# A change to a kernel

A Trainium2 kernel in raw Bass. Each change is traced through the code before it is run; then its result is given, and at the end why.

## The inputs

From the reference program:

~~~python
D_MODEL = 1024
BATCH = 1
SEQ = 512
DEPTH = 2
GRID_W = 64
CTX_LEN = 256
HEAD_DIM = 64
ROPE_BASE = 10000.0
EPS = 1e-6
NEG_INF = -1e30
ATTN_SCALE = HEAD_DIM ** -0.5
Q_BLOCK = 128
CHUNK = 128
A_GROUPS = 4
A_GROUP_DIM = 128
A_WIDTH = A_GROUPS * A_GROUP_DIM
B_HEADS = 4
B_QK_WIDTH = 2 * B_HEADS * HEAD_DIM
B_V_DIM = 2 * HEAD_DIM
B_V_WIDTH = B_HEADS * B_V_DIM
KV_START = 2 * A_WIDTH + B_QK_WIDTH
EVEN_IN = 2 * A_WIDTH + 2 * B_QK_WIDTH + B_V_WIDTH
EVEN_OUT = A_WIDTH + B_V_WIDTH
C_HEADS = 16
C_KV_HEADS = 4
C_GROUP = C_HEADS // C_KV_HEADS
WINDOW = 128
C_Q_WIDTH = C_HEADS * HEAD_DIM
C_KV_WIDTH = C_KV_HEADS * HEAD_DIM
C_IN = C_Q_WIDTH + 2 * C_KV_WIDTH
FFN_HIDDEN = ((8 * D_MODEL + 3 * 256 - 1) // (3 * 256)) * 256
N_EVEN = (DEPTH + 1) // 2
N_ODD = DEPTH // 2
ALPHA = (2 * DEPTH) ** 0.25
BETA = (8 * DEPTH) ** -0.25
LN_EPS = 1e-6
D_FF = ((math.ceil(8 * D_MODEL / 3) + 255) // 256) * 256
RWKV_HEAD = 64
D_A = 3 * D_MODEL // 4
H_A = D_A // RWKV_HEAD
def setup_inputs(seed=0):
    out = dict(first_inputs(seed))
    for name, value in second_inputs(seed + 1).items():
        if name != "x":
            out[name + "_2"] = value
    return out
def setup_inputs(seed=0):
    import zlib
    import numpy as np
    out = dict(_drawn_inputs(seed))
    spreads = {}
    factors = {'norm1_g': 8.0,
     'norm2_g': 6.718,
     'sgu_b': 3.604,
     'diff_lq1': 200.0,
     'diff_lk1': 4.423,
     'diff_lq2': 4.447,
     'diff_subln_g': 8.0,
     'odd_sink': 8.0,
     'final_g': 2.812,
     'ctx_2': 14.806,
     'ada_b_2': 5.44,
     'ev_w2_2': 8.0,
     'ev_a0_2': 8.0,
     'ev_a2_2': 6.339,
     'ev_k_k_2': 170.932,
     'ev_k_a_2': 6.936,
     'ev_r_k_2': 3.054,
     'ev_lnx_g_2': 200.0,
     'ev_lnx_b_2': 200.0,
     'ev_pool_scale_2': 37.187,
     'od_rpb_2': 64.0}
    for name, (base, spread) in spreads.items():
        noise = np.random.default_rng([zlib.crc32(name.encode()), seed]).standard_normal(out[name].shape)
        drawn = base * np.exp(spread * noise) if base else spread * noise
        out[name] = __import__('jax').numpy.asarray(drawn.astype(out[name].dtype))
    for name, factor in factors.items():
        out[name] = (out[name] * factor).astype(out[name].dtype)
    return out
~~~

## The kernel

This version passes the check below. Parts that the changes do not touch are left out, as marked.

~~~python
import math
from contextlib import ExitStack
import concourse.bass as bass
from concourse import mybir
F32 = mybir.dt.float32
F32R = mybir.dt.float32r
ALU = mybir.AluOpType
ACT = mybir.ActivationFunctionType
AX = mybir.AxisListType
P = 128
D = 1024
KC = D // P
# ... lines 13 to 18 left out
HALF = FC // 2
SIDE = 4
RING = 4
SLOT = HALF * P
EPS = 1e-6
GN_EPS = 64e-5
ALPHA = 4 ** 0.25
# ... lines 26 to 28 left out
NCH = TOK // RC
# ... lines 30 to 32 left out
HUGE = 3.0e38
# ... lines 34 to 43 left out
PAIRCOL = {n: c for c, n in enumerate(["mu0r", "mu0k", "mu0v", "mu1r", "mu1k", "mu1v", "w0_0", "w0_1", "a0_0", "a0_1",
# ... lines 45 to 47 left out
NROWS = 784
class Stage:
# ... lines 50 to 61 left out
    def sem(self, name):
        s = self.k.nc.alloc_semaphore(f"{self.name}_{self.k.stage_no}_{name}", num=self.ids.pop(0))
        self.mine.append(s)
        return s
    def sb(self, name, shape, dtype=F32):
        return self.k.tmp.enter_context(self.k.nc.sbuf_tensor(f"{self.name}_{self.k.stage_no}_{name}", shape, dtype))
# ... lines 68 to 75 left out
class Feed:
    def __init__(self, k, plan, ring, name):
        self.plan, self.at = plan, 0
        self.ring = ring
        self.landed = [k.nc.alloc_semaphore(f"{name}_landed{s}") for s in range(RING)]
# ... lines 81 to 83 left out
        for _, n, pattern in plan:
# ... lines 85 to 88 left out
        _, _, pattern = self.plan[stage]
        slot = pattern[j][0]
        before = self.base[stage][slot] + sum(1 for e in pattern[:j] if e[0] == slot)
        return slot, before, sum(1 for e in pattern if e[0] == slot)
    def issue(self, sp, stage, i, ahead=None, only=None):
        for j, (slot, src, mul, off) in enumerate(self.plan[stage][2]):
# ... lines 95 to 119 left out
    def wait(self, pe, i, j):
        slot, before, per = self.count(self.at, j)
        pe.wait_ge(self.landed[slot], 16 * per * i + 16 * (before + 1))
        return slot
# ... lines 124 to 126 left out
        slot, before, per = self.count(self.at, j)
        eng.wait_ge(self.used[slot], per * i + before + 1)
class Split:
    def __init__(self, k, st, slots, width=KC * P):
        self.k, self.slots = k, slots
        self.high = st.sb("high", [P, slots, width], F32R)
        self.low = st.sb("low", [P, slots, width], F32R)
        self.products, self.high_ready = st.sem("products"), st.sem("high_ready")
    def start(self, pe):
        pe.sem_inc(self.products, self.slots)
    def entry(self, i, j, base):
        return len(self.k.feed.plan[self.k.feed.at][2]) * i + base + j
    def write_high(self, act, i, j, base=0):
        feed = self.k.feed
        slot, before, per = feed.count(feed.at, j)
        w = feed.plan[feed.at][2][j][1].shape[2]
        act.wait_ge(feed.landed[slot], 16 * per * i + 16 * (before + 1))
        act.wait_ge(self.products, self.entry(i, j, base) + 1)
        act.activation(self.high[:, j % self.slots, 0:w], feed.ring[:, slot, 0:w], ACT.Copy).then_inc(self.high_ready, 1)
    def write_low(self, pool, i, j, base=0):
        feed = self.k.feed
        slot, before, per = feed.count(feed.at, j)
        w = feed.plan[feed.at][2][j][1].shape[2]
        pool.wait_ge(self.high_ready, self.entry(i, j, base) + 1)
        pool.tensor_tensor(self.low[:, j % self.slots, 0:w], feed.ring[:, slot, 0:w],
                           self.high[:, j % self.slots, 0:w].bitcast(F32), ALU.subtract).then_inc(feed.used[slot], 1)
    def wait(self, pe, i, j):
        feed = self.k.feed
        slot, before, per = feed.count(feed.at, j)
        pe.wait_ge(feed.used[slot], per * i + before + 1)
        return j % self.slots
    def wait_done(self, eng, i, j, base=0):
        eng.wait_ge(self.products, self.entry(i, j, base) + 1 + self.slots)
    def products_of(self, pe, dst, weights, values, first=True, last=True):
        pairs = ((0, 0), (0, 1), (1, 0))
        for n, (a, b) in enumerate(pairs):
            mm = pe.matmul(dst, weights[a], values[b], start=first and n == 0, stop=last and n == 2)
        return mm
class ModulationProducts:
# ... lines 166 to 168 left out
        self.pick4, self.pick = st.sb("mod_pick4", [P, 4, 2]), st.sb("mod_pick", [P, 2])
# ... lines 170 to 174 left out
    def scalar(self, act):
        act.wait_ge(self.zeroed, 1)
        for s, name in enumerate(self.names):
            ins = act.activation(self.vec[:, :, s], col(self.k, name, 0, KC), ACT.Silu)
        ins.then_inc(self.vec_ready, 1)
    def vector(self, dve):
        dve.memset(self.vec[:, :, :], 0.0).then_inc(self.zeroed, 1)
        dve.wait_ge(self.pick_landed, 16)
        for q in (0, 2):
            dve.tensor_tensor(self.pick4[:, q, :], self.pick4[:, q, :], self.pick4[:, q + 1, :], ALU.add)
        dve.drain()
        dve.tensor_tensor(self.pick[:, :], self.pick4[:, 0, :], self.pick4[:, 2, :], ALU.add).then_inc(self.pick_ready, 1)
# ... lines 187 to 191 left out
class SideModulation:
# ... lines 193 to 195 left out
        self.products = ModulationProducts(k, st, names)
        self.rows = st.sb("side_rows", [P, 512])
        self.rows_copied, self.turned = st.sem("side_rows_copied"), st.sem("side_turned")
        self.bank, self.acc = k.ps[:, 6, 0:2 * 48], k.ps[:, 7, :]
    def accumulate(self, pe, i, group):
        side = self.k.side
        if isinstance(group, int) and group == 0:
            pe.wait_ge(self.products.vec_ready, 1)
        else:
            pe.wait_ge(self.rows_copied, group)
        for j in range(4):
            slot = side.wait(pe, i, j)
# ... lines 208 to 210 left out
    def copy(self, dve, i, group):
# ... lines 212 to 214 left out
        dve.tensor_copy(self.rows[:, :], self.acc).then_inc(self.rows_copied, 1)
    def turn(self, pe, group):
        pe.wait_ge(self.rows_copied, group + 1)
        if isinstance(group, int) and group == 0:
            pe.wait_ge(self.products.pick_ready, 1)
# ... lines 220 to 224 left out
        both = self.bank.rearrange("p (n s) -> p n s", s=2)
        for s in range(2):
            dve.tensor_tensor(self.k.mod_next[:, :, s], both[:, :, s], bias, ALU.add)
def spans(tokens):
    return [(0, LAT, 0), (LAT, TOK, 1)] if tokens == TOK else [(0, LAT, 0)]
class K:
    pass
def program(nc, io, out):
# ... lines 233 to 236 left out
    with ExitStack() as ctx:
        def sb(name, shape):
            return ctx.enter_context(nc.sbuf_tensor(name, shape, F32))
        k.h = sb("h", [P, KC, TOK])
# ... lines 241 to 247 stand in the diff
        k.setup_sem = nc.alloc_semaphore("setup_sem")
        k.out_sem = nc.alloc_semaphore("out_sem")
# ... lines 250 to 254 left out
        k.feed = Feed(k, weight_plan(io), k.ring, "weights")
# ... lines 256 to 305 left out
    def __init__(self, k, split, mo_tokens, qkv=None, lora=False):
        self.k, self.split, self.mo_tokens, self.qkv, self.lora = k, split, mo_tokens, qkv, lora
# ... lines 308 to 333 left out
    k.split = split
    k.hn = (new("hn_high", F32R), new("hn_low", F32R)) if split else new("hn", F32)
# ... lines 336 to 373 left out
def col(k, name, at=0, n=1):
# ... lines 375 to 378 left out
def load_inputs(k):
    with Stage(k, "load") as st:
# ... lines 381 to 385 left out
            sp.wait_ge(k.setup_sem, 32)
# ... lines 387 to 392 stand in the diff
    with Stage(k, "store") as st:
# ... lines 394 to 397 left out
def modulation(k, c, cc, bias, layer):
    feed = k.feed
    GROUPS = 12
    with ExitStack() as k.tmp, Stage(k, "modulation") as st:
        products = ModulationProducts(k, st, (c, cc))
        rows = st.sb("rows", [P, 2, 512])
        rows_copied, turned, group_read = st.sem("rows_copied"), st.sem("turned"), st.sem("group_read")
        acc, outs = k.ps[:, 0:2, :], k.ps[:, 2, 0:2 * 48]
        norm = rms_stream(k, st, TOK, "mixer", 0, bank=5, r=3)
        loaded = st.sem("stream_loaded")
        sums = StreamSums(k, st, TOK, 5, loaded, 0, [norm.sq[:, c, :] for c in range(4)])
# ... lines 409 to 423 left out
        def _(pe):
# ... lines 425 to 429 left out
            pe.wait_ge(products.vec_ready, 1)
            for g in range(GROUPS):
                if g >= 2:
                    pe.wait_ge(rows_copied, g - 1)
                for j in range(RING):
                    slot = feed.wait(pe, g, j)
# ... lines 436 to 438 left out
                if g == 1:
                    pe.wait_ge(products.pick_ready, 1)
# ... lines 441 to 444 left out
                elif g == KC + 1:
# ... lines 446 to 448 left out
        def _(dve):
            products.vector(dve)
            for g in range(GROUPS):
                feed.wait_done(dve, g, RING - 1)
                if g >= 2:
# ... lines 454 to 460 stand in the diff
            both = outs.rearrange("p (n s) -> p n s", s=2)
# ... lines 462 to 464 left out
def pad_bias(k, sp, zeros):
    sp.dma_start(k.padded.rearrange("(p r) c -> p r c", p=120),
                 zeros[0:120, 0:PADW].unsqueeze(1).to_broadcast([120, 2, PADW])).then_inc(k.bias_sem, 16)
# ... lines 468 to 480 left out
        mm = pe.matmul(k.ps[32 * i:32 * i + 32, bank, 0:q], k.ones[:, 0:32], values[:, q * i:q * (i + 1)], start=first, stop=last)
    return mm
class StreamSums:
    def __init__(self, k, st, tokens, bank, updated, base, squares=None):
        self.k, self.tokens, self.bank, self.updated, self.base, self.sq = k, tokens, bank, updated, base, squares
# ... lines 486 to 491 left out
    def tensor(self, pe, c):
        if self.sq:
            pe.wait_ge(self.squared, c + 1)
            values = self.sq[c % len(self.sq)]
        else:
            pe.wait_ge(self.updated, self.base + c + 1)
            values = self.k.h[:, c, 0:self.tokens]
        quarter_sums(self.k, pe, self.bank, values, self.tokens // 4, c == 0, c == KC - 1).then_inc(self.summed, 1)
# ... lines 500 to 514 stand in the diff
        return self.k.ps[:, bank, 0:self.q]
    def split(self, dve):
        dve.drain()
        dve.tensor_scalar(self.high[:, :], self.factor[:, :], 1.0, None, ALU.mult)
        dve.drain()
# ... lines 520 to 530 stand in the diff
class NormedStream:
    def __init__(self, k, st, tokens, scale_at, shift_at, gain, offset=None, kept=False, context=False, by_columns=False,
                 squares=None, root_stays=False, rooted=False, bank=6, r=2):
        self.rooted = rooted
        self.k, self.tokens, self.normed = k, tokens, LAT if context else tokens
        self.scale_at, self.shift_at, self.gain, self.offset = scale_at, shift_at, gain, offset
        self.kept, self.context, self.by_columns = kept, context, by_columns
        self.sums = None if rooted else TokenSums(k, st, self.normed)
        self.sq = st.sb("norm_sq", [P, 4, TOK]) if squares is None else squares
        self.gains, self.shifts = st.sb("norm_gains", [P, KC, 2]), st.sb("norm_shifts", [P, KC, 2])
        self.bank, self.root = bank, region(k, r, self.normed)
        self.squared, self.summed = st.sem("norm_squared"), st.sem("norm_summed")
        self.var_ready, self.root_ready = st.sem("norm_var_ready"), st.sem("norm_root_ready")
        self.split_ready, self.spread, self.scaled = st.sem("norm_root_split"), st.sem("norm_root_spread"), st.sem("norm_stream_scaled")
        self.high_ready, self.low_ready, self.low_pool = st.sem("norm_stream_high"), st.sem("norm_stream_low"), st.sem("norm_low_pool")
# ... lines 546 to 558 left out
    def wait(self, pe, c):
        if c in self.by_pool:
            pe.wait_ge(self.low_pool, self.by_pool.index(c) + 1)
        else:
            pe.wait_ge(self.low_ready, c + 1 - sum(1 for e in self.by_pool if e < c))
    def after_split(self, pool):
        pool.wait_ge(self.split_ready, 1)
    def gpsimd(self, pool, only=None):
        k, n = self.k, self.tokens
        for c in self.by_pool if only is None else (only,):
            pool.wait_ge(self.high_ready, c + 1)
            pool.tensor_tensor(k.hn[1][:, c, 0:n], self.sq[:, c % 4, 0:n], k.hn[0][:, c, 0:n].bitcast(F32),
                               ALU.subtract).then_inc(self.low_pool, 1)
    def tensor(self, pe):
        n = self.normed
        if self.offset is not None:
            pe.wait_ge(self.mean_split, 1)
            self.sums.spread(pe, self.root).then_inc(self.mean_spread, 1)
            for c in range(KC):
                pe.wait_ge(self.squared, c + 1)
                self.sums.add(pe, self.bank, self.sq[:, c % 4, 0:n], c == 0, c == KC - 1).then_inc(self.summed, 1)
        pe.wait_ge(self.split_ready, 1)
        self.sums.spread(pe, self.root).then_inc(self.spread, 1)
    def squares(self, act):
        n = self.normed
        for c in range(KC):
            act.wait_ge(self.centred, c + 1)
            if c >= 4:
                act.wait_ge(self.summed, c - 3)
            act.activation(self.sq[:, c % 4, 0:n], self.k.h[:, c, 0:n], ACT.Square).then_inc(self.squared, 1)
    def scalar(self, act):
        if self.offset is not None:
            self.squares(act)
        self.roots(act)
    def roots(self, act):
        act.wait_ge(self.var_ready, 1)
        act.activation(self.sums.factor[:, :], self.sums.factor[:, :], ACT.Sqrt).then_inc(self.root_ready, 1)
    def high(self, act, chunks=range(KC)):
        k = self.k
        for c in chunks:
# ... lines 599 to 601 left out
            for a, b, s in spans(self.tokens):
                src = self.sq[:, self.slot(c), a:b]
                dst = self.sq[:, 2 + c % 2, a:b] if self.by_columns else src if c in self.by_pool else k.hn[0][:, c, a:b]
# ... lines 605 to 608 left out
                for to, part in pieces:
                    ins = act.activation(to, part, ACT.Identity, bias=self.shifts[:, c, s:s + 1])
            if self.by_columns or c in self.by_pool:
                act.drain()
                slot = 2 + c % 2 if self.by_columns else c % 4
                ins = act.activation(k.hn[0][:, c, 0:self.tokens], self.sq[:, slot, 0:self.tokens], ACT.Copy)
            ins.then_inc(self.high_ready, 1)
    def slot(self, c):
        return c % 2 if self.by_columns else c % 4
    def low(self, dve, c):
        k = self.k
        dve.wait_ge(self.high_ready, c + 1)
# ... lines 621 to 625 left out
        for a, b, s in spans(self.tokens):
            ins = dve.scalar_tensor_tensor(out=k.hn[1][:, c, a:b], in0=self.sq[:, c % 4, a:b], scalar=self.shifts[:, c, s:s + 1],
                                           in1=k.hn[0][:, c, a:b].bitcast(F32), op0=ALU.add, op1=ALU.subtract)
        ins.then_inc(self.low_ready, 1)
    def scale(self, dve, c):
        if c - 4 in self.by_pool:
            dve.wait_ge(self.low_pool, self.by_pool.index(c - 4) + 1)
        elif c >= 4 and self.by_pool:
            dve.drain()
        for a, b, s in spans(self.tokens):
            dst, src, gain = self.sq[:, self.slot(c), a:b], self.k.h[:, c, a:b], self.gains[:, c, s:s + 1]
            if b > self.normed:
                ins = dve.tensor_scalar(dst, src, gain, None, ALU.mult)
            else:
                ins = dve.scalar_tensor_tensor(out=dst, in0=src, scalar=gain, in1=self.root[:, a:b], op0=ALU.mult, op1=ALU.mult)
# ... lines 641 to 666 stand in the diff
    def prepare(self, dve):
        k = self.k
        for s in range(2):
            scale = k.mod[:, self.scale_at * KC:(self.scale_at + 1) * KC, s]
            if s and self.context:
                dve.tensor_scalar(self.gains[:, :, s], scale, 1.0, None, ALU.add)
            else:
                dve.scalar_tensor_tensor(out=self.gains[:, :, s], in0=scale, scalar=1.0, in1=self.gain, op0=ALU.add, op1=ALU.mult)
            if self.offset is not None:
                dve.scalar_tensor_tensor(out=self.shifts[:, :, s], in0=scale, scalar=1.0, in1=self.offset, op0=ALU.add, op1=ALU.mult)
        shift = k.mod[:, self.shift_at * KC:(self.shift_at + 1) * KC, :]
        if self.offset is not None:
            dve.drain()
            dve.tensor_tensor(self.shifts[:, :, :], self.shifts[:, :, :], shift, ALU.add)
        else:
            dve.tensor_copy(self.shifts[:, :, :], shift)
        if self.kept:
            dve.tensor_scalar(self.keeps[:, 0, :], self.gain, ALPHA, None, ALU.mult)
            if self.offset is not None:
                dve.tensor_scalar(self.keeps[:, 1, :], self.offset, ALPHA, None, ALU.mult)
# ... lines 687 to 701 left out
    def keep(self, dve):
# ... lines 703 to 707 left out
        if self.context:
            ins = dve.tensor_scalar(k.h[:, :, n:TOK], k.h[:, :, n:TOK], ALPHA, None, ALU.mult)
        for c in range(KC if self.offset is not None else 0):
            ins = dve.tensor_scalar(k.h[:, c, 0:n], k.h[:, c, 0:n], self.keeps[:, 1, c:c + 1], None, ALU.add)
        ins.then_inc(self.keep_done, 1)
# ... lines 713 to 717 left out
    scale_at, shift_at = (1, 0) if which == "mixer" else (4, 3)
    return NormedStream(k, st, tokens, scale_at, shift_at, col(k, "ln_g", n * KC, KC), col(k, "ln_b", n * KC, KC), kept=True, **more)
# ... lines 720 to 737 stand in the diff
        sq = st.sb("sq", [P, 4, TOK])
        mean_split, mean_spread, centred = st.sem("mean_split"), st.sem("mean_spread"), st.sem("centred")
        squared, summed, var_ready, root_ready = st.sem("squared"), st.sem("summed"), st.sem("var_ready"), st.sem("root_ready")
# ... lines 741 to 747 left out
        def _(pe):
# ... lines 749 to 752 left out
                sums.add(pe, 1, sq[:, c % 4, 0:tokens], c == 0, c == KC - 1).then_inc(summed, 1)
            pe.wait_ge(split_ready, 1)
            sums.spread(pe, rstd).then_inc(spread, 1)
        @st.block.scalar
        def _(act):
            for c in range(KC):
                act.wait_ge(centred, c + 1)
                if c >= 4:
                    act.wait_ge(summed, c - 3)
                act.activation(sq[:, c % 4, 0:tokens], k.h[:, c, 0:tokens], ACT.Square).then_inc(squared, 1)
            act.wait_ge(var_ready, 1)
            act.activation(sums.factor[:, :], sums.factor[:, :], ACT.Sqrt).then_inc(root_ready, 1)
            for c in range(KC):
                act.wait_ge(scaled, c + 1)
# ... lines 767 to 780 stand in the diff
            dve.wait_ge(spread, 1)
            for c in range(KC):
                dve.tensor_tensor(k.h[:, c, 0:tokens], k.h[:, c, 0:tokens], rstd, ALU.mult).then_inc(scaled, 1)
def tile_products(k, pe, i, j, dst, src, tokens, split=None, chunks=range(KC), first=True, last=True):
    slot = split.wait(pe, i, j) if split else k.feed.wait(pe, i, j)
    for a, b, _ in spans(tokens):
        for n, c in enumerate(chunks):
            lo, hi = first and n == 0, last and n == len(chunks) - 1
            cols = slice(n * P, (n + 1) * P)
# ... lines 790 to 794 left out
    if split:
        mm.then_inc(split.products, 1)
    else:
        k.feed.done(mm, j)
def token_products(k, pe, i, j, dst, src, tokens, split):
    slot = split.wait(pe, i, j)
    for t in range(tokens // P):
        ts = slice(t * P, (t + 1) * P)
        for c in range(KC):
            cols = slice(c * P, (c + 1) * P)
            mm = split.products_of(pe, dst[:, ts], (src[0][:, c, ts], src[1][:, c, ts]),
                                   (split.high[:, slot, cols], split.low[:, slot, cols]), c == 0, c == KC - 1)
    mm.then_inc(split.products, 1)
def wide_token_products(k, pe, dst, src, t, slots, split):
    ts = slice(t * P, (t + 1) * P)
    for c in range(KC):
        cols = slice(c * P, (c + 1) * P)
        mm = split.products_of(pe, dst, (src[0][:, c, ts], src[1][:, c, ts]),
                               (split.high[:, slots, cols], split.low[:, slots, cols]), c == 0, c == KC - 1)
# ... lines 814 to 820 stand in the diff
        sq = st.sb("sq", [P, 2, tokens]) if squares else None
        sums = StreamSums(k, st, tokens, 6, updated, 0, [sq[:, 0, :], sq[:, 1, :]] if squares else None)
# ... lines 823 to 828 left out
        def _(pool):
            st.clear_last(pool)
            with pool.Fori(0, 2) as i:
                for j in range(4):
                    split.write_low(pool, i, j)
        @st.block.scalar
        def _(act):
            split.write_high(act, 0, 0)
            for c in range(KC):
# ... lines 838 to 843 stand in the diff
                if squares:
                    sums.scalar(act, n)
        @st.block.tensor
        def _(pe):
            split.start(pe)
            split.wait(pe, 0, 0)
            for c in range(KC):
                pe.wait_ge(low_ready, c + 1)
                for a, b, _ in spans(tokens):
                    mm = split.products_of(pe, region(k, 0)[:, a:b], (split.high[:, 0, c * P:(c + 1) * P], split.low[:, 0, c * P:(c + 1) * P]),
                                           (mixed[0][:, c, a:b], mixed[1][:, c, a:b]), c == 0, c == KC - 1)
            mm.then_inc(split.products, 1)
# ... lines 856 to 863 left out
        def _(dve):
            for c in range(KC):
                dve.wait_ge(high_ready, c + 1)
# ... lines 867 to 875 left out
def residual(k, dve, tokens, gate_at, n, r):
    for a, b, s in spans(tokens):
        hs = k.h[:, bass.ds(n, 1), a:b].rearrange("p a t -> p (a t)")
        ins = dve.scalar_tensor_tensor(out=hs, in0=region(k, r)[:, a:b], scalar=k.mod[:, bass.ds(n + gate_at * KC, 1), s],
                                       in1=hs, op0=ALU.mult, op1=ALU.add)
    return ins
def feed_forward(k, tokens, gate_at, squares, stream, next_c=None, next_bias=None):
# ... lines 883 to 889 stand in the diff
            k.tmp = rest
        hid = st.sb("hid_high", [P, HALF, tokens], F32R), st.sb("hid_low", [P, HALF, tokens], F32R)
# ... lines 892 to 897 left out
        sums = StreamSums(k, st, tokens, 4, y_free, 10, [gate] if squares else None)
# ... lines 899 to 914 left out
        def _(pool):
            st.clear_last(pool)
            for h in range(2):
                for at, e in sections(h):
                    feed.at = at
                    if feed.plan[at][1] > 1:
                        with pool.Fori(0, feed.plan[at][1]) as i:
                            for j in range(4):
                                split.write_low(pool, i, j, e)
# ... lines 924 to 930 stand in the diff
            feed.at = base
        @st.block.tensor
        def _(pe):
            split.start(pe)
            for h in range(2):
                (first, _), (up, _), (down, _) = sections(h)
                def chunk(i, p, n):
                    pe.wait_ge(gated, n + (HALF * h + 1))
                    tile_products(k, pe, i, 2 * p, GATE, k.hn, tokens, split)
# ... lines 940 to 965 left out
                slot = split.wait(pe, 0, 0)
# ... lines 967 to 972 left out
                mm.then_inc(split.products, 1)
# ... lines 974 to 982 left out
        def _(act):
            act.sem_inc(gated, 1)
            for h in range(2):
                (first, e), (up, e1), (down, e2) = sections(h)
                def store_high(n):
                    act.wait_ge(multiplied, n + (HALF * h + 2))
                    act.activation(hid[0][:, bass.ds(n, 1), :].rearrange("p a t -> p (a t)"), whole,
                                   ACT.Copy).then_inc(hid_high_ready, 1)
# ... lines 991 to 997 left out
                else:
# ... lines 999 to 1002 left out
                    if next_c:
                        sm.products.scalar(act)
# ... lines 1005 to 1011 left out
                        gate_chunk(i, p, e1)
# ... lines 1013 to 1018 stand in the diff
                    if h and squares:
# ... lines 1020 to 1022 left out
        def _(dve):
            dve.sem_inc(multiplied, 1)
            dve.sem_inc(y_free, 2)
            for h in range(2):
                (first, e), (up, e1), (down, e2) = sections(h)
                def chunk(i, p, n, eb):
# ... lines 1029 to 1032 left out
                    high = hid[0][:, bass.ds(n, 1), :].rearrange("p a t -> p (a t)").bitcast(F32)
                    dve.tensor_tensor(hid[1][:, bass.ds(n, 1), :].rearrange("p a t -> p (a t)"), whole, high,
                                      ALU.subtract).then_inc(hid_low_ready, 1)
# ... lines 1036 to 1042 stand in the diff
                if next_c:
                    sm.copy(dve, 0, 6 * h)
# ... lines 1045 to 1065 left out
        feed.at = base + 6
# ... lines 1067 to 1072 left out
def project_in(k, name, work, slots, q_tokens, rope=False, more=None, stream=None):
    feed = k.feed
    T = TOK // P
    entries, at = [], 0
    for _, tiles, _ in work:
# ... lines 1078 to 1081 left out
    with ExitStack() as k.tmp, Stage(k, name) as st:
        split = Split(k, st, slots)
        norm = stream(st) if stream else None
# ... lines 1085 to 1102 left out
        @st.block.gpsimd
        def _(pool):
# ... lines 1105 to 1112 stand in the diff
        @st.block.tensor
        def _(pe):
# ... lines 1115 to 1127 left out
            for n, (kind, tiles, _) in enumerate(work):
                if kind == "v":
                    for e in range(len(tiles)):
                        split.wait(pe, 0, entries[n] + e)
                    first = entries[n] % slots
                    for t in range(T):
# ... lines 1134 to 1139 left out
                        else:
                            mm.then_inc(split.products, len(tiles))
# ... lines 1142 to 1154 left out
        def _(act):
# ... lines 1156 to 1166 left out
            for n, (kind, tiles, first) in enumerate(work):
                last = entries[n] + len(tiles) - 1
                if kind == "v":
                    if norm and norm.kept and not groups:
                        act.wait_ge(norm.keep_done, 1)
                    for t in range(T):
# ... lines 1173 to 1176 left out
                        bank = 4 + (groups * T + t) % 2
                        act.activation(k.v[:, t, P * first:P * (first + len(tiles))], k.ps[:, bank, 0:P * len(tiles)],
                                       ACT.Copy).then_inc(values_copied, 1)
                    groups += 1
                    refill(n)
                else:
                    split.wait_done(act, 0, last)
                    refill(n)
                    dst, tokens, scale = place(n)
                    src, again = region(k, ranks[n] % 2, tokens), dst.shape[1] - tokens
                    if again:
                        act.activation(dst[:, tokens:tokens + again], src[:, 0:again], ACT.Copy, scale=scale)
                    act.activation(dst[:, 0:tokens], src, ACT.Copy, scale=scale).then_inc(feature_copied, 1)
# ... lines 1190 to 1196 stand in the diff
                split.write_low(dve, 0, 0)
            if rope:
                dve.wait_ge(landed, 48)
                for f, n in enumerate(features):
# ... lines 1201 to 1209 left out
class PairAttention:
# ... lines 1211 to 1219 left out
        self.sums = st.sb("sums", [P, 2, 2])
# ... lines 1221 to 1235 left out
    def tensor(self, pe):
        k, steps = self.k, self.steps
        before = 2 if self.narrow else 1
        def scores(n):
            step = steps[n]
            if n >= before:
                pe.wait_ge(self.max_ready, 2 * (n - before) + 2)
            for at, (a, b, key) in enumerate(step["parts"]):
                for s in range(2):
                    rows = slice(64 * s, 64 * s + 64)
# ... lines 1246 to 1258 left out
        def values(n):
            step = steps[n]
            pe.wait_ge(self.turned_ready, 2 * n + 2)
            if step["first"] and step["pair"] >= 2:
                pe.wait_ge(self.out_read, step["pair"] - 1)
            tiles = step["values"]
# ... lines 1265 to 1280 left out
    def prepare(self, dve, n, s, parts, bound=HUGE):
        dve.wait_ge(self.scores_done, 2 * n + s + 1)
        if n:
            dve.wait_ge(self.exp_done, 2 * n + s - 1)
        for m, (a, b, added) in enumerate(parts):
            last = m == len(parts) - 1
            least = self.negmax[:, n % 2, s:s + 1] if last else self.least[:, n % 2, s:s + 1]
            ins = dve.tensor_tensor_reduce(self.scores[:, s, self.lead + a:self.lead + b], self.score_area(n, s)[:, a:b], added,
                                           -1.0, bound, ALU.add, ALU.min, least)
            if last:
                ins.then_inc(self.max_ready, 1)
            else:
                dve.drain()
                bound = least
# ... lines 1295 to 1331 left out
        dst, src = self.k.mo[:, pair, :], self.out(pair)
# ... lines 1333 to 1335 left out
def gating_mlp(k):
    nc, feed = k.nc, k.feed
    T, G = TOK // P, 4
    with Stage(k, "gating") as st:
        split = Split(k, st, 5)
        norm = rms_stream(k, st, TOK, "mixer", 0, rooted=True, r=3, squares=k.mo[:, 0:4, :])
        u, v = k.q, k.v
        wst = st.sb("wst", [P, G, P])
        rows = st.sb("rows", [P, NROWS])
# ... lines 1345 to 1349 left out
        var_ready, root_ready = st.sem("var_ready"), st.sem("root_ready")
# ... lines 1351 to 1453 left out
def diff_attention(k):
    H, T = 4, TOK // P
    N = H * T
    with Stage(k, "diff") as st:
        ident, ident_landed = st.sb("ident", [P, P]), st.sem("ident_landed")
        rows, rows_landed = st.sb("rows", [P, NROWS]), st.sem("rows_landed")
# ... lines 1460 to 1466 left out
        sums, ratio = st.sb("sums", [P, 2, N]), st.sb("ratio", [P, 2, 2])
        o, osq = st.sb("o", [P, N, P]), st.sb("osq", [P, T, P])
        squares, scale = st.sb("squares", [P, N]), st.sb("scale", [P, N])
# ... lines 1470 to 1633 left out
def window_attention(k):
    with Stage(k, "window") as st:
        mask, = constants(k, st, "window_mask")
        rows, sinks = st.sb("rows", [P, NROWS]), st.sb("sinks", [P, 16])
# ... lines 1638 to 1656 left out
        N = len(steps)
# ... lines 1658 to 1678 left out
            def prepare(n):
                step = steps[n]
                for s in range(2):
                    bound = sink(step["pair"], s)
                    if step["first"]:
                        if n:
                            dve.wait_ge(att.exp_done, 2 * n + s - 1)
                        dve.tensor_copy(att.scores[:, s, 0:1], bound)
                    att.prepare(dve, n, s, [(0, step["n"], step["mask"])], bound)
# ... lines 1688 to 1702 left out
        at = a - (16 * g - 8)
# ... lines 1704 to 1708 left out
def neighbourhood_attention(k):
    LEFT = {0: [(128, 256), (64, 128)], 1: [(128, 384)], 2: [(256, 512)], 3: [(384, 512), (0, 64)]}
    AT, WIDTH = (256, 0, 0, 448), (192, 256, 256, 192)
    with Stage(k, "neighbour") as st:
# ... lines 1713 to 1732 left out
        N = len(steps)
# ... lines 1734 to 1777 left out
        def _(dve):
            def prepare(n):
                pair, g = steps[n]["pair"], steps[n]["g"]
                for s in range(2):
                    if g == 0:
                        dve.wait_ge(bias_ready, 2 * pair + s + 1)
                    w = WIDTH[g]
                    added = bias[:, pair % 2, s, AT[g]:AT[g] + w]
                    att.prepare(dve, n, s, [(0, w, added), (w, w + CTX, zeros[:, :])])
# ... lines 1787 to 1796 left out
def shift_mix(dve, dst, raw, own, before, after):
    for op in range(3):
        for a, n, off in ((0, LAT, 1), (LAT, CTX, LAT + 2)):
            d = dst[:, a:a + n]
            if op == 0:
                ins = dve.tensor_scalar(d, raw[:, off:off + n], own, None, ALU.mult)
            else:
                o = off - 1 if op == 1 else off + 1
                ins = dve.scalar_tensor_tensor(out=d, in0=raw[:, o:o + n], scalar=before if op == 1 else after, in1=d,
# ... lines 1806 to 1811 left out
def lora_and_pooling(k):
    feed = k.feed
    wide_high, wide_low, gate = k.lora
    with Stage(k, "lora") as st:
        inputs = k.mo[:, 0:2, :]
        wd, ad, gd = inputs[:, 0, :], inputs[:, 1, :], gate[:, :]
        split = Split(k, st, 2)
# ... lines 1819 to 1829 left out
        zeroed, copied, mixed, landed, pooled_ready, products = (st.sem("zeroed"), st.sem("copied"), st.sem("mixed"),
                                                                 st.sem("landed"), st.sem("pooled_ready"), st.sem("pool_products"))
        saved, high_ready = st.sem("stream_saved"), st.sem("wide_high_ready")
# ... lines 1833 to 1841 left out
            sp.wait_ge(saved, 16)
        @st.block.gpsimd
# ... lines 1844 to 1850 stand in the diff
            pool.memset(raw[:, :, :], 0.0).then_inc(zeroed, 1)
            for j in range(2, 5):
                split.write_low(pool, 0, j)
        @st.block.tensor
        def _(pe):
# ... lines 1856 to 1858 left out
            tile_products(k, pe, 0, 2, region(k, 2), k.hn, TOK, split)
# ... lines 1860 to 1871 left out
            mm.then_inc(products, 1)
        @st.block.scalar
        def _(act):
# ... lines 1875 to 1879 left out
            for at, j in enumerate(LORA_ORDER):
# ... lines 1881 to 1883 left out
                for a, n, off in (((0, LAT, 1), (LAT, CTX, LAT + 2)) if j < 3 else seqs):
                    dst = raw[:, j, off:off + n] if j < 3 else pads[0][:, j - 3, off:off + n]
                    ins = act.activation(dst, region(k, at % 4)[:, a:a + n], ACT.Copy)
                ins.then_inc(copied, 1)
            act.wait_ge(mixed, 3)
            act.activation(wide_high[:, 1, :], ad, ACT.Copy).then_inc(high_ready, 1)
# ... lines 1890 to 1892 left out
            act.activation(wide_high[:, 0, :], wd, ACT.Copy).then_inc(high_ready, 1)
            act.wait_ge(products, 1)
            for j in range(2):
                act.activation(k.mo[:, 6 + j, :], region(k, 1 + j), ACT.Identity, scale=col(k, "pool_scale", j))
# ... lines 1897 to 1903 stand in the diff
            dve.tensor_scalar(own[:, :], own[:, :], -1.0, 1.0, ALU.mult, ALU.add)
            dve.drain()
            dve.wait_ge(copied, 2)
            for n, (left, right) in enumerate(((1, 0), (1, 1), (2, 2), (4, 4))):
# ... lines 1908 to 1922 left out
            for a, n, off in seqs:
                ins = dve.tensor_tensor(pooled[:, :, a:a + n], pooled[:, :, a:a + n], pads[0][:, :, off:off + n], ALU.subtract)
            ins.then_inc(pooled_ready, 1)
# ... lines 1926 to 1928 left out
            for n, m in enumerate((1, 0)):
                dve.wait_ge(high_ready, n + 1)
# ... lines 1931 to 1933 left out
class HeadSums:
    def __init__(self, k, st):
        self.k = k
        self.bones, self.pick = st.sb("bones", [P, P]), st.sb("pick", [P, 4, P])
        self.zeroed, self.landed = st.sem("pick_zeroed"), st.sem("bones_landed")
    def clear(self, pool):
        pool.memset(self.pick[:, :, :], 0.0).then_inc(self.zeroed, 1)
# ... lines 1941 to 1947 left out
    def wait(self, eng):
        eng.wait_ge(self.landed, 144)
# ... lines 1950 to 1963 left out
def rwkv_in(k):
# ... lines 1965 to 1967 left out
    with Stage(k, "rwkv_in") as st:
        split = Split(k, st, 4)
        sums = HeadSums(k, st)
# ... lines 1971 to 1976 left out
        rooted, inverted, spread, unit_ready = st.sem("rooted"), st.sem("inverted"), st.sem("spread"), st.sem("unit_ready")
# ... lines 1978 to 1998 left out
        def _(pool):
            st.clear_last(pool)
            sums.clear(pool)
            for e in range(1, 3 * PAIRS):
                split.write_low(pool, 0, e)
                if e == 1:
                    for at in (0, LAT + 1, TOK + 2):
                        ins = pool.memset(raw[:, :, at:at + 1], 0.0)
                    ins.then_inc(padded, 1)
# ... lines 2008 to 2084 left out
def rwkv_pairs(k):
# ... lines 2086 to 2088 left out
    GR = NCH // 2
# ... lines 2090 to 2095 left out
        sums = HeadSums(k, st)
# ... lines 2097 to 2104 left out
        eps, zeros = st.sb("eps", [P, 1]), st.sb("zeros", [P, P])
# ... lines 2106 to 2119 left out
        factor = st.sb("factor", [P, 2, 2, NCH])
# ... lines 2121 to 2617 left out
            def centre(j, d):
                dve.drain()
                middle = fade[:, :, RC // 2]
                dve.tensor_tensor(grow[:, :, :], fade[:, :, :], middle.unsqueeze(2).to_broadcast([P, NCH, RC + 1]),
                                  ALU.subtract).then_inc(S["cum_ready"], 1)
# ... lines 2623 to 2828 left out
    same = (i // RC) == (j // RC)
# ... lines 2830 to 2847 left out
    both = np.concatenate([x["x"][0], x["ctx"][0]], 0)
# ... lines 2849 to 2895 left out
~~~

## The check

Each version is built for the chip and then run in the instruction-level simulator with its race detector on. The run must end, and the outputs must be finite and agree with the reference within bounds. A version can fail by a data race, a semaphore race, a deadlock, NaN or inf, wrong values, a read of memory that it has not written, or a refusal by the build. The simulator fills memory that was never written with NaN and refuses most reads of bytes that still belong to an earlier tile.

## Change 1, to the kernel above

~~~diff
--- before.py
+++ after.py
@@ -241,7 +241,8 @@
         k.ring = sb("ring", [P, RING, SLOT])
         k.small = sb("small", [P, NSMALL])
         k.mod, k.mod_next = sb("mod_even", [P, 6 * KC, 2]), sb("mod_odd", [P, 6 * KC, 2])
-        k.ones = sb("ones", [P, P])
+        k.ones_r = ctx.enter_context(nc.sbuf_tensor("ones", [P, P], F32R))
+        k.ones = k.ones_r[:, :].bitcast(F32)
         k.eps = sb("eps", [P, 2])
         k.ps = ctx.enter_context(nc.psum_tensor("ps", [P, 8, 512], F32))
         k.psf = k.ps[:, :, :].rearrange("p b n -> p (b n)")
@@ -387,6 +388,8 @@
         @st.block.vector
         def _(dve):
             dve.memset(k.ones[:, :], 1.0)
+            dve.drain()
+            dve.tensor_scalar(k.ones_r[:, :], k.ones[:, :], 1.0, None, ALU.mult)
             dve.memset(k.eps[:, 0:1], EPS)
             dve.memset(k.eps[:, 1:2], GN_EPS)
 def store(k, out):
@@ -454,7 +457,6 @@
                     dve.wait_ge(turned, g - 1)
                 dve.tensor_copy(rows[:, g % 2, :], acc[:, g % 2, :]).then_inc(rows_copied, 1)
                 if g == KC:
-                    norm.sums.build(dve)
                     dve.wait_ge(sums.summed, KC)
                     norm.factor(dve)
             dve.wait_ge(turned, GROUPS)
@@ -500,15 +502,8 @@
 class TokenSums:
     def __init__(self, k, st, tokens):
         self.k, self.n, self.q = k, tokens, tokens // 4
-        self.pick = st.sb("pick", [P, 4, P], F32R)
         self.factor = st.sb("factor", [P, self.q])
         self.high, self.low = st.sb("factor_high", [P, self.q], F32R), st.sb("factor_low", [P, self.q], F32R)
-    def build(self, dve):
-        dve.tensor_scalar(self.pick[:, :, :], self.k.ones[:, :].unsqueeze(1).to_broadcast([P, 4, P]), 0.0, None, ALU.mult)
-        dve.drain()
-        for i in range(4):
-            rows = slice(32 * i, 32 * i + 32)
-            dve.tensor_scalar(self.pick[rows, i, :], self.k.ones[rows, :], 1.0 / 32, None, ALU.mult)
     def add(self, pe, bank, values, first, last):
         return quarter_sums(self.k, pe, bank, values, self.q, first, last)
     def total(self, bank):
@@ -520,11 +515,12 @@
         return dve.tensor_tensor(self.low[:, :], self.factor[:, :], self.high[:, :].bitcast(F32), ALU.subtract)
     def spread(self, pe, dst):
         for i in range(4):
+            rows = slice(32 * i, 32 * i + 32)
             edges = [self.q * i] + [e for e in (512,) if self.q * i < e < self.q * (i + 1)] + [self.q * (i + 1)]
             for a, b in zip(edges, edges[1:]):
                 cols = slice(a - self.q * i, b - self.q * i)
-                pe.matmul(dst[:, a:b], self.pick[:, i, :], self.high[:, cols], start=True, stop=False)
-                mm = pe.matmul(dst[:, a:b], self.pick[:, i, :], self.low[:, cols], start=False, stop=True)
+                pe.matmul(dst[:, a:b], self.k.ones_r[rows, :], self.high[rows, cols], start=True, stop=False)
+                mm = pe.matmul(dst[:, a:b], self.k.ones_r[rows, :], self.low[rows, cols], start=False, stop=True)
         return mm
 def by_groups(x):
     return x.rearrange("p (r j c) -> p j r c", r=8, c=8)
@@ -641,26 +637,27 @@
         ins.then_inc(self.scaled, 1)
     def centre(self, dve):
         n, sums = self.normed, self.sums
-        dve.tensor_scalar(sums.factor[:, :], sums.total(self.bank), -1.0 / D, None, ALU.mult)
+        dve.tensor_scalar(sums.factor[:, :], sums.total(self.bank), -1.0 / (32 * D), None, ALU.mult)
         sums.split(dve).then_inc(self.mean_split, 1)
         dve.wait_ge(self.mean_spread, 1)
         for c in range(KC):
             dve.tensor_tensor(self.k.h[:, c, 0:n], self.k.h[:, c, 0:n], self.root, ALU.add).then_inc(self.centred, 1)
-    def vector(self, dve):
-        if not self.rooted:
-            self.sums.build(dve)
-            if self.offset is not None:
-                self.centre(dve)
-            else:
-                self.factor(dve)
-        self.prepare(dve)
+    def vector(self, dve, weights=None):
         if self.offset is not None:
+            self.centre(dve)
             dve.wait_ge(self.summed, KC)
-            self.factor(dve)
+        if self.rooted:
+            self.prepare(dve)
+        else:
+            self.factor(dve, self.prepare)
+        if weights:
+            weights()
         self.apply(dve)
-    def factor(self, dve):
+    def factor(self, dve, meanwhile=None):
         sums = self.sums
-        dve.tensor_scalar(sums.factor[:, :], sums.total(self.bank), 1.0 / D, EPS, ALU.mult, ALU.add).then_inc(self.var_ready, 1)
+        dve.tensor_scalar(sums.factor[:, :], sums.total(self.bank), 1024.0 / D, 1024 * EPS, ALU.mult, ALU.add).then_inc(self.var_ready, 1)
+        if meanwhile:
+            meanwhile(dve)
         dve.wait_ge(self.root_ready, 1)
         dve.reciprocal(sums.factor[:, :], sums.factor[:, :])
         sums.split(dve).then_inc(self.split_ready, 1)
@@ -720,18 +717,29 @@
 def early_products(k, pe, norm, split, tiles):
     LAG = 2
     for step in range(KC + LAG * (len(tiles) - 1)):
-        if step < KC:
-            norm.wait(pe, step)
-        for n, (e, dst, tokens) in enumerate(tiles):
-            c = step - LAG * n
-            if not 0 <= c < KC:
-                continue
-            slot, cols = split.wait(pe, 0, e) if c == 0 else e % split.slots, slice(c * P, (c + 1) * P)
-            for a, b, _ in spans(tokens):
-                mm = split.products_of(pe, dst[:, a:b], (split.high[:, slot, cols], split.low[:, slot, cols]),
-                                       (k.hn[0][:, c, a:b], k.hn[1][:, c, a:b]), c == 0, c == KC - 1)
-            if c == KC - 1:
-                mm.then_inc(split.products, 1)
+        for low in range(2):
+            if step < KC and low:
+                norm.wait(pe, step)
+            elif step < KC:
+                pe.wait_ge(norm.high_ready, step + 1)
+            for n, (e, dst, tokens) in enumerate(tiles):
+                c = step - LAG * n
+                if not 0 <= c < KC:
+                    continue
+                if c == 0 and low:
+                    split.wait(pe, 0, e)
+                elif c == 0:
+                    pe.wait_ge(split.high_ready, e + 1)
+                slot, cols = e % split.slots, slice(c * P, (c + 1) * P)
+                for a, b, _ in spans(tokens):
+                    high, values = split.high[:, slot, cols], k.hn[0][:, c, a:b]
+                    if low:
+                        pe.matmul(dst[:, a:b], split.low[:, slot, cols], values, start=False, stop=False)
+                        mm = pe.matmul(dst[:, a:b], high, k.hn[1][:, c, a:b], start=False, stop=c == KC - 1)
+                    else:
+                        pe.matmul(dst[:, a:b], high, values, start=c == 0, stop=False)
+                if c == KC - 1 and low:
+                    mm.then_inc(split.products, 1)
 def layer_norm(k, tokens, which, bank):
     with ExitStack() as k.tmp, Stage(k, "layernorm") as st:
         sums = TokenSums(k, st, tokens)
@@ -767,14 +775,13 @@
                 act.activation(k.h[:, c, 0:tokens], k.h[:, c, 0:tokens], ACT.Identity, scale=g[:, c:c + 1], bias=b[:, c:c + 1])
         @st.block.vector
         def _(dve):
-            sums.build(dve)
-            dve.tensor_scalar(sums.factor[:, :], sums.total(bank), -1.0 / D, None, ALU.mult)
+            dve.tensor_scalar(sums.factor[:, :], sums.total(bank), -1.0 / (32 * D), None, ALU.mult)
             sums.split(dve).then_inc(mean_split, 1)
             dve.wait_ge(mean_spread, 1)
             for c in range(KC):
                 dve.tensor_tensor(k.h[:, c, 0:tokens], k.h[:, c, 0:tokens], mean, ALU.add).then_inc(centred, 1)
             dve.wait_ge(summed, KC)
-            dve.tensor_scalar(sums.factor[:, :], sums.total(1), 1.0 / D, EPS, ALU.mult, ALU.add).then_inc(var_ready, 1)
+            dve.tensor_scalar(sums.factor[:, :], sums.total(1), 1024.0 / D, 1024 * EPS, ALU.mult, ALU.add).then_inc(var_ready, 1)
             dve.wait_ge(root_ready, 1)
             dve.reciprocal(sums.factor[:, :], sums.factor[:, :])
             sums.split(dve).then_inc(split_ready, 1)
@@ -814,7 +821,7 @@
     return mm
 def project_out(k, tokens, gate_at, squares, restore=False):
     with ExitStack() as k.tmp, Stage(k, "project") as st:
-        split = Split(k, st, 2)
+        split, table = Split(k, st, 2), st.sb("table", [P, 1])
         mixed = st.sb("mixed_high", [P, KC, tokens], F32R), st.sb("mixed_low", [P, KC, tokens], F32R)
         high_ready, low_ready = st.sem("mixed_high_ready"), st.sem("mixed_low_ready")
         updated, restored = st.sem("stream_updated"), st.sem("stream_restored")
@@ -838,6 +845,7 @@
                 act.activation(mixed[0][:, c, :], k.mo[:, c, 0:tokens], ACT.Copy).then_inc(high_ready, 1)
                 if c == 1:
                     split.write_high(act, 0, 1)
+            act.activation(table[:, :], k.eps[:, 0:1], ACT.Sqrt)
             for n in range(KC):
                 if n + 2 < KC:
                     split.write_high(act, (n + 2) // 4, (n + 2) % 4)
@@ -883,7 +891,7 @@
     feed, side = k.feed, k.side
     FIRST, UP, DOWN = 2, 4 * (HALF // 2), 8
     with ExitStack() as k.tmp, Stage(k, "feed") as st:
-        split = Split(k, st, 2, SLOT)
+        split, table = Split(k, st, 2, SLOT), st.sb("table", [P, 1])
         with ExitStack() as front:
             rest, k.tmp = k.tmp, front
             norm = stream(st)
@@ -924,7 +932,7 @@
                     else:
                         if e == 0:
                             norm.after_split(pool)
-                        for j in range(2):
+                        for j in range(2 if e else 1, 2):
                             split.write_low(pool, 0, j, e)
                         if e == 0:
                             norm.gpsimd(pool)
@@ -1013,6 +1021,8 @@
                 feed.at = down
                 split.write_high(act, 0, 0, e2)
                 store_high(HALF - 1)
+                if h:
+                    act.activation(table[:, :], k.eps[:, 0:1], ACT.Sqrt)
                 for n in range(DOWN):
                     if n + 1 < DOWN:
                         split.write_high(act, (n + 1) // 4, (n + 1) % 4, e2)
@@ -1036,7 +1046,7 @@
                     dve.drain()
                 feed.at, side.at = first, side_base + 2 * h
                 if h == 0:
-                    norm.vector(dve)
+                    norm.vector(dve, lambda: split.write_low(dve, 0, 0))
                     if next_c:
                         sm.products.vector(dve)
                 chunk(0, 0, 0, e)
@@ -1105,8 +1115,7 @@
             st.clear_last(pool)
             if norm:
                 norm.after_split(pool)
-                for e in range(2):
-                    split.write_low(pool, 0, e)
+                split.write_low(pool, 0, 1)
                 norm.gpsimd(pool)
             for e in range(2 if norm else 1, at):
                 split.write_low(pool, 0, e)
@@ -1190,7 +1199,7 @@
         @st.block.vector
         def _(dve):
             if norm:
-                norm.vector(dve)
+                norm.vector(dve, lambda: split.write_low(dve, 0, 0))
                 if norm.kept:
                     norm.keep(dve)
             else:
@@ -1844,7 +1853,6 @@
         def _(pool):
             st.clear_last(pool)
             norm.after_split(pool)
-            split.write_low(pool, 0, 0)
             split.write_low(pool, 0, 1)
             norm.gpsimd(pool)
             pool.memset(pads[0][:, :, :], 0.0)
@@ -1897,7 +1905,7 @@
         @st.block.vector
         def _(dve):
             mu = lambda d, j: col(k, "mu_lora", 3 * d + j)
-            norm.vector(dve)
+            norm.vector(dve, lambda: split.write_low(dve, 0, 0))
             norm.keep(dve)
             dve.tensor_tensor(own[:, :], col(k, "mu_lora", 0, 3), col(k, "mu_lora", 3, 3), ALU.add)
             dve.drain()
~~~

### Trace

1. Hunks in order.
 - Line 241: `ones` becomes F32R storage; `k.ones` is an F32 view of the same bytes.
 - Line 387: a drain and an in-place `tensor_scalar` from `k.ones` to `k.ones_r`.
 - Lines 454 and 500: `pick` and `build` removed.
 - Line 520: `spread` contracts 32 rows at partition 32i against `ones_r`, into the same `dst` columns.
 - Line 641: scale factors change; `vector` takes `weights`; `factor` takes `meanwhile`.
 - Line 720: `early_products` is split into a high pass and a low pass, with waits on both `high_ready` semaphores.
 - Line 767: layer norm gets the same scale factors.
 - Lines 814/838/883/1013: a `[P, 1]` `table` and dummy Sqrt activations.
 - Line 924: pool loop `range(2 if e else 1, 2)`.
 - Lines 1036/1105/1190/1844/1897: the low half of entry 0 moves from pool to DVE.

2. `ones`. `dve.memset(k.ones[:, :], 1.0)`, then `dve.drain()`, then the F32R write over the same addresses. The drain separates write from read, each element is read and written at its own address, and 1.0 is unchanged by rounding. The later reader `quarter_sums` takes `k.ones[:, 0:32]`, still an F32 view. Nothing is unwritten here.

3. Scale in `spread`. `quarter_sums` uses 32 columns of ones, so partitions 32i to 32i+31 hold the same quarter sum. The old `pick` averaged with 1/32; the new contraction adds 32 equal values. The mean uses `-1.0 / (32 * D)`, and 32 times that is -1/D. The root uses 1024·(sum/D + EPS), whose reciprocal square root is 1/32 of the wanted one; 32 copies restore it. The values agree in `centre`, `factor` and `layer_norm`.

4. Removed `build`: its readers were the two `self.pick[:, i, :]` operands, both replaced by `ones_r[rows, :]`. It held no semaphore. Before `factor`, `modulation` keeps `dve.wait_ge(sums.summed, KC)`. In `vector`, the old order build, centre, prepare, wait, factor becomes centre, wait, factor with prepare inside. `prepare` writes `gains` and `shifts`, and `apply` still follows it; the `sums.split` drain lies between. For `rooted`, `prepare` alone remains.

5. Does `spread` make row tiles collide? For 768 tokens q is 192: i=0 writes columns 0–191 and i=1 writes 192–383, the same bank, from row groups 0 and 32. The Trainium skill's PSUM page states that two TensorE writes from different row tiles into one bank must not run together, and that software must keep them apart. No semaphore stands between them here. On silicon this is a hazard; whether the check's race detector examines two accesses on the one TensorE queue is not settled by the printed code. It stays an open risk.

6. `early_products`, tile n=0. Step 0 waits `norm.high_ready` ≥ 1 and `split.high_ready` ≥ e+1, then issues high×high with start. Pass 1 waits `norm.wait(pe, 0)` and `used`, then adds two products. A middle trip, step 2, also starts tile n=1 at c=0. At c=7, stop is on the last low product and `products` rises once. The three products are those of `products_of`, and each operand has a wait on its producer: `high` from `write_high`, `hn[0]` from `ins.then_inc(self.high_ready, 1)`.

7. DVE `write_low(dve, 0, 0)` waits `split.high_ready` ≥ 1. It sits before `apply`, while ScalarE's `norm.high` needs `scaled` from `apply`. ScalarE therefore has to do `write_high` of entry 0 before `norm.high`; those ScalarE lines are left out. In project_in's branch without `norm`, DVE already performs this call, so the operands are legal.
 Can pool's later increments of the same `used[slot]` mix with it? Reuse of the ring slot follows a wait on `used` or `products`, so entry 0's increment comes first.

8. The Sqrt dummies read `k.eps[:, 0:1]`, written in `load_inputs`, and write `table`, which nothing reads. 4 bytes per partition is small growth.

9. `project_in` pool: formerly e=0,1; now `split.write_low(pool, 0, 1)`, then from 2. DVE supplies 0. Complete. Lora: DVE 0, pool 1, then `range(2, 5)`. Complete.

10. `feed_forward` pool. The branch `if feed.plan[at][1] > 1` handles up and down with a Fori over j=0..3. The else branch handles `first`, with entries j=0 and j=1.
 - h=0, e=0: `range(1, 2)` gives j=1; DVE's lambda gives j=0 with base 0. Both low halves are written.
 - h=1: is e nonzero? `entry` counts cumulatively on `products`, and `if e == 0` guards `norm.gpsimd`, which pairs with DVE's `if h == 0: norm.vector(...)`. So e counts the first half's entries, at least FIRST plus up plus DOWN. Then `range(2 if e else 1, 2)` is `range(2, 2)`, which is empty.

11. Can another line supply h=1's entries 0 and 1? The pool body ends with `if e == 0: norm.gpsimd(pool)` and then `feed.at = base`. DVE's new call is under `if h == 0`. Lines left out of DVE's `chunk` are unchanged, and the old pool loop `range(2)` wrote both entries, so an unchanged second writer would already have counted twice. No writer remains.

12. What follows at h=1: PE's first gate product calls `tile_products(..., split)`, whose `split.wait` does `pe.wait_ge(feed.used[slot], per * i + before + 1)`. `before` includes all earlier stages' uses, so earlier increments reach only `before`. The missing increment is the one `.then_inc(feed.used[slot], 1)` in `write_low`. Could a later stage's increment fill in? Pool's next `write_low` waits on `high_ready` for up entries, and their `write_high` waits on `products` of entries PE has not finished. PE waits for ever, and ScalarE, DVE and pool stall behind it.

13. Weighing: the starvation in step 12 occurs on every schedule, in every `feed_forward` call. The row-tile sharing of step 5 comes earlier in time but depends on whether the detector covers two accesses of one queue. The forecast is that PE hangs at the second half's first gate tile.

Verdict before the run: it deadlocks (chance of passing: 3 in 100).

### Result

The version failed with a data race.

~~~text
PsumBankConflict: PSUM bank conflict (core 0): PE WRITE(ps) and the earlier PE WRITE(ps) both use PSUM bank 6, partitions 0-31, and nothing orders them: the earlier instruction is PE instruction #390 and engine PE is only synchronized with PE instructions through #348. PSUM collision: two Tensor Engine matmuls from different row tiles (stationary operands at SBUF partitions 0 and 32, tiling mode 32x128) write the same PSUM bank quadrant (partitions 0-127 and 0-127) without ordering. The PE array runs different row tiles of one tiling mode concurrently; on trn2 this is NRT error 1004 (PSUM_COLLISION) at 4 or more fp32 columns per matmul and silently wrong sums at 1-2 columns.
Prior Instruction I-622 :  PE Matmult out=[dt.float32@ps_set+3072:[[4096, 128], [1, 192]]] in=[dt.float32r@modulation_2_factor_low_set:[[192, 32], [1, 192]], dt.float32r@ones_set:[[128, 32], [1, 128]]] start_tensor_calc=False stop_tensor_calc=True tile_size=(32, 128) tile_position=(0, 0) 
Current Instruction I-623 :  PE Matmult out=[dt.float32@ps_set+3264:[[4096, 128], [1, 192]]] in=[dt.float32r@modulation_2_factor_high_set+6144:[[192, 32], [1, 192]], dt.float32r@ones_set+4096:[[128, 32], [1, 128]]] start_tensor_calc=True stop_tensor_calc=False tile_size=(32, 128) tile_position=(32, 0) 
~~~

## Trying a fix

Step 5: in `spread`, I-622 (i=0, columns 0–191, position (0, 0)) and I-623 (i=1, from 192, position (32, 0)) share bank 6 unordered. Here a PE drain can separate the row tiles. Step 10's empty `range(2, 2)` also needs mending: pool owes the second half both entries.

~~~diff
--- before.py
+++ after.py
@@ -517,4 +517,6 @@
         for i in range(4):
             rows = slice(32 * i, 32 * i + 32)
+            if i:
+                pe.drain()
             edges = [self.q * i] + [e for e in (512,) if self.q * i < e < self.q * (i + 1)] + [self.q * (i + 1)]
             for a, b in zip(edges, edges[1:]):
@@ -933,5 +935,5 @@
                         if e == 0:
                             norm.after_split(pool)
-                        for j in range(2 if e else 1, 2):
+                        for j in range(0 if e else 1, 2):
                             split.write_low(pool, 0, j, e)
                         if e == 0:
~~~

Each later row tile now starts after the earlier one's writes have finished, for every caller of `spread`; both products of one quarter stay in one row tile. Pool again writes entries 0 and 1 when e is nonzero, and only entry 1 when DVE writes 0. No semaphore count changes. The risks are whether the detector accepts a PE drain as ordering, and whether ScalarE's left-out lines write entry 0's high half before `norm.high`. Chance of passing: 75 in 100.

The patched version passed the check.

The run confirms that PE drains order the row tiles for this check; the patched version was not run on a chip. The drains cure the collision and give up overlap between row tiles; `pick` stays removed. "No semaphore count changes" is false of `used`: in the second half, pool adds two increments. The pool hunk was not run alone, and its hang was never shown. The forecast's risk about ScalarE's left-out lines did not show.

## Why change 1 failed

The Trainium skill's PSUM page decides the case: different row tiles may not write one PSUM bank at the same time, and software must order them. Before the change, the full-height `pick`, zero outside its quarter, left no row tiles. For the second fault, each entry whose `used` count PE awaits needs one `write_low`.

A chip would be harmed too: both message and page give error 1004 at 4 or more fp32 columns, and here there are 192.

The trace in hindsight. Step 5 reached the exact pair and found "No semaphore stands between them here." It then left open whether the detector examines accesses "on the one TensorE queue". The page's rule makes exactly that case a hazard on the chip, and the message shows that the check examines it too.

Step 13 ranked it below the hang, although by its own words it comes earlier. The run stopped in the modulation stage, before any `feed_forward`.

The hang of steps 10 to 12 was therefore never reached; the printed lines make it likely. That `e` is nonzero in the second half is inferred in step 10, because the lines of `sections` are left out.

Step 7's claim that ring-slot reuse follows a wait on `used` or `products` rests on no printed line.

To carry over. When a change narrows a matmul's contraction to partition slices such as `32 * i`, check whether matmuls from different row tiles of one tiling mode write the same PSUM bank quadrant with nothing ordering them, neither a wait nor a drain; one TensorE queue does not order them.
